# A change to a kernel

A Trainium2 kernel in Tile. Each change is traced through the code before it is run; then its result is given, and at the end why.

## The inputs

From the reference program:

~~~python
D_MODEL = 1024
BATCH = 1
SEQ = 1024
DEPTH = 2
CHUNK = 64
N_MIXERS = 2
N_RWKV = (DEPTH + 1) // 2
N_SSM = DEPTH // 2
RWKV_HEAD = 64
RWKV_HEADS = D_MODEL // RWKV_HEAD
DECAY_LORA = 64
AAA_LORA = 64
GATE_LORA = 160
GN_EPS = 64e-5
SSM_GROUP = 16
SSM_GROUPS = D_MODEL // SSM_GROUP
SSM_STATE = 64
D_FF = 4 * D_MODEL
DN_ALPHA = (2.0 * DEPTH) ** 0.25
DN_BETA = (8.0 * DEPTH) ** -0.25
LN_EPS = 1e-5
kernel_name = "rwkv7_s5_interleaved_deepnorm_trunk"
~~~

The reference program's inputs, by name, type and shape:

~~~text
x: float32 [1, 1024, 1024]
ln_g: float32 [4, 1024]
ln_b: float32 [4, 1024]
rw_mu: float32 [1, 6, 1024]
rw_w0: float32 [1, 1024]
rw_w1: float32 [1, 1024, 64]
rw_w2: float32 [1, 64, 1024]
rw_a0: float32 [1, 1024]
rw_a1: float32 [1, 1024, 64]
rw_a2: float32 [1, 64, 1024]
rw_g1: float32 [1, 1024, 160]
rw_g2: float32 [1, 160, 1024]
rw_k_k: float32 [1, 1024]
rw_k_a: float32 [1, 1024]
rw_r_k: float32 [1, 16, 64]
rw_wr: float32 [1, 1024, 1024]
rw_wk: float32 [1, 1024, 1024]
rw_wv: float32 [1, 1024, 1024]
rw_wo: float32 [1, 1024, 1024]
rw_lnx_g: float32 [1, 1024]
rw_lnx_b: float32 [1, 1024]
s5_a_re: float32 [1, 64, 64]
s5_a_im: float32 [1, 64, 64]
s5_log_dt: float32 [1, 64]
s5_b_re: float32 [1, 64, 64, 16]
s5_b_im: float32 [1, 64, 64, 16]
s5_c_re: float32 [1, 64, 16, 64]
s5_c_im: float32 [1, 64, 16, 64]
s5_d: float32 [1, 1024]
s5_w_glu: float32 [1, 1024, 2048]
mlp_w1: float32 [2, 1024, 4096]
mlp_w2: float32 [2, 4096, 1024]
~~~

## The kernel

This version passes the check below. Parts that the changes do not touch are left out, as marked.

~~~python
import math
from contextlib import ExitStack, contextmanager
import concourse.bass as bass
import concourse.tile as tile
from concourse import mybir
from concourse.masks import make_identity
F32 = mybir.dt.float32
F32R = mybir.dt.float32r
AF = mybir.ActivationFunctionType
ALU = mybir.AluOpType
AX = mybir.AxisListType
PSUM = bass.MemoryType.PSUM
DRAM = bass.MemoryType.DRAM
C = 1024
T = 1024
HT = 512
KT = 8
L = 64
KB2 = 2
INS1 = 12
INS2 = 13
VSH = (-1, 2, 2, 4, 64)
INS3 = 12
PACE = None
# ... lines 25 to 27 left out
LNG = (1, 3, 5)
LNT = (2, 5)
TB = 2
LN8R = 400000
MIXR = 100
W0B = 5
ARB = 5
GB = (2, 3, 4)
GV = True
AEN = (0, 0, 0, 0)
SEN = False
KBB = 2
KTB = 4
OB = 2
GTB = 1
LGB = 1
GWT = 'sq'
RK = (6000, 3000, 1000, 2500, 2000, 7000, 2600)
PB = 3
STB = 3
EB = (1, 1, 1, 1, (), 1)
GNG = (0, 0)
XM0 = False
G1L = True
WLG = (3, (), 0, 1)
STO = ()
STE = "scalar"
MIX0R = 1500
LNU = (6,)
VM = ((0, 1, 3), (1, 3))
DECAY = math.exp(-0.5)
ALPHA = math.sqrt(2.0)
GN_EPS = 64e-5
LN_EPS = 1e-5
PV = ["mu0", "mu1", "mu2", "mu3", "mu4", "mu5", "w0", "a0", "k_k", "k_a", "r_k",
      "g0", "g1", "g2", "g3", "b0", "b1", "b2", "b3", "d"]
def trunk(ctx, tc, A):
    nc = tc.nc
    V, S, G, PE, SP = nc.vector, nc.scalar, nc.gpsimd, nc.tensor, nc.sync
    cp = ctx.enter_context(tc.tile_pool(name="cp", bufs=1))
    dr = ctx.enter_context(tc.tile_pool(name="dr", bufs=1, space=DRAM))
    wp = ctx.enter_context(tc.tile_pool(name="wp", bufs=3))
    ap = ctx.enter_context(tc.tile_pool(name="ap", bufs=1))
    tp = ctx.enter_context(tc.tile_pool(name="tp", bufs=2))
    pd = ctx.enter_context(tc.tile_pool(name="pd", bufs=3, space=PSUM))
    pl = ctx.enter_context(tc.tile_pool(name="pl", bufs=1, space=PSUM))
    pa = ctx.enter_context(tc.tile_pool(name="pa", bufs=2, space=PSUM))
    pc = ctx.enter_context(tc.tile_pool(name="pc", bufs=2, space=PSUM))
    @contextmanager
    def rank(base):
        keep = tc.cur_priority
        tc.cur_priority = base
        yield
        tc.cur_priority = keep
    kctx = ctx.enter_context(ExitStack())
    kp = kctx.enter_context(tc.tile_pool(name="kp", bufs=1))
    ident = cp.tile([128, 128], F32, name="ident")
    make_identity(nc, ident)
    pv = cp.tile([128, len(PV), KT], F32, name="pv")
    SP.dma_start(pv, A["pv"])
    pvh = cp.tile([128, 2, KT], F32, name="pvh")
    V.tensor_scalar(pvh, pv[:, 6:8], 0.5, None, op0=ALU.mult)
    kam = cp.tile([128, KT], F32, name="kam")
    V.tensor_scalar(kam, pv[:, PV.index("k_a")], -1.0, 1.0, op0=ALU.mult, op1=ALU.add)
    half = cp.tile([128, 1], F32, name="half")
    V.memset(half, 0.5)
    mum = cp.tile([128, 6, KT], F32, name="mum")
    V.tensor_scalar(mum, pv[:, 0:6], -1.0, 1.0, op0=ALU.mult, op1=ALU.add)
    def vec(n, k):
        i = PV.index(n)
        return pv[:, i, k : k + 1]
    ones_c = cp.tile([128, 128], F32, name="ones_c")
    V.memset(ones_c, 1.0 / C)
    hsel = cp.tile([128, 2], F32, name="hsel")
# ... lines 102 to 104 left out
    rksel = cp.tile([128, KT, 2], F32, name="rksel")
# ... lines 106 to 109 left out
    cmask = kp.tile([128, 8, L], F32, name="cmask")
    V.memset(cmask, 1.0)
    V.memset(cmask[:, :, 0:1], 0.0)
    mhalf = cp.tile([128, 64], F32, name="mhalf")
    V.memset(mhalf, -0.5)
    esum = cp.tile([128, 8], F32, name="esum")
    V.tensor_reduce(esum, ident.rearrange("p (b u) -> p b u", u=16), axis=AX.X, op=ALU.add)
    emask = cp.tile([128, 2], F32, name="emask")
    V.tensor_reduce(emask, esum.rearrange("p (b e) -> p e b", e=2), axis=AX.X, op=ALU.add)
    amask = cp.tile([128, 1, 2, L], F32, name="amask")
    V.memset(amask, 1.0)
    for p0 in (0, 64):
        for j, base in ((0, -1), (1, 0)):
# ... lines 123 to 126 left out
            )
    def split(src, hi, lo, e=None):
        S.copy(hi, src)
        (e or V).tensor_sub(lo, src, hi.bitcast(F32))
    def turn(out, x, idt, upper):
        if upper:
            PE.matmul(out, x, idt, start=True, stop=True)
        else:
            PE.transpose(out, x, idt)
    nw = [0]
    low = {}
    def wload(src, kt, n, key=None):
        step = 512 // n
        out = []
        for k0 in range(0, kt, step):
            kept = low.get((key, k0)) if key else None
            raw = wp.tile([128, step, n], F32, tag="wraw", name="wraw", bufs=2)
            SP.dma_start(raw, src[:, k0 : k0 + step])
            hi = wp.tile([128, step, n], F32R, tag="whi", name="whi")
            lo = wp.tile([128, step, n], F32R, tag="wlo", name="wlo")
            nw[0] += 1
            if kept is not None:
                SP.dma_start(lo.bitcast(F32).rearrange("p k n -> p (k n)"), kept)
                S.copy(hi, raw)
            else:
                split(raw, hi, lo, G if nw[0] % WLG[0] in WLG[1] and WLG[2] <= nw[0] < WLG[3] else V)
                if key:
                    low[key, k0] = dr.tile([128, 512], F32, name=f"low{len(low)}")
                    SP.dma_start(low[key, k0], lo.bitcast(F32).rearrange("p k n -> p (k n)"))
            out += [(hi[:, k], lo[:, k]) for k in range(step)]
        return out
    bulk, hops = [], []
    ST = getattr(nc, STE)
    def mmb(p, w, x, **kw):
        bulk.append((PE.matmul(p, w, x, **kw).ins, x.shape[-1]))
    def mm3(p, whi, wlo, xh, xl, first, last):
        mmb(p, whi, xh, start=first, stop=False)
        mmb(p, whi, xl, start=False, stop=False)
        mmb(p, wlo, xh, start=False, stop=last)
    def pace(first, pauses, step):
        at, lim = 0, []
# ... lines 168 to 173 left out
        for ins, n in bulk:
            while j + 1 < len(lim) and lim[j + 1][0] <= done:
                j += 1
            if j >= 0 and done < at:
                tc.add_manual_dep(ins, lim[j][1], mybir.DependencyInfo(
                    mybir.DependencyClass.NoSync, mybir.DependencyReason.DATA), reason="pace")
            done += n
    def dense(p, w, xs):
        n = len(xs)
        for k in range(n):
            mm3(p, w[k][0], w[k][1], xs[k][0], xs[k][1], k == 0, k == n - 1)
    def optile(H, hl):
        if H == 1:
            return sp.tile([128, HT], F32R, tag="oB" + hl, name="oB" + hl, bufs=8)
        return ap.tile([128, HT], F32R, tag="oA" + hl, name="oA" + hl, bufs=8)
    def operand(src, H=0, e=None):
        h, l = optile(H, "h"), optile(H, "l")
        split(src, h, l, e)
        return h, l
    def psd():
        return pd.tile([128, HT], F32, tag="d", name="d")
    names = ["r", "k", "sg", "a", "g", "y"]
    scr = {n: dr.tile([C, T], F32, name="s_" + n) for n in names}
    scr["v"] = dr.tile([T, C], F32, name="s_v")
    carry_p = cp.tile([128, 3], F32, name="carry_p")
    pick = cp.tile([128, 2, 128], F32, name="pick")
    for j in range(2):
        V.tensor_copy(pick[:, j].rearrange("p (q n) -> p q n", q=4),
                      ident[:, 64 * j : 64 * j + 32].unsqueeze(1).broadcast_to([128, 4, 32]))
    def rwkv_proj(H):
        t0 = H * HT
        xs = []
        def wraw(nm, k0):
            w = wp.tile([128, 4, 128], F32, tag="wraw", name="wsc", bufs=2)
            SP.dma_start(w, A[nm][:, k0 : k0 + 4])
            return w
        first = []
        for k in range(KT):
            t = ap.tile([128, HT + 1], F32, tag="xs", name="xs", bufs=8)
# ... lines 213 to 220 left out
        def spare(tag, n, bufs, pool=kp):
            t = pool.tile([128, n, HT], F32R, tag=tag, name="oS", bufs=bufs)
            return [t[:, k] for k in range(n)]
        def spare0():
            t = spare("vsa", 2, 2) + spare("vsa", 2, 2)
            for _ in range(4):
                t += spare("kbt", 1, KTB)
            t += [stash[:, k, l] for k in (1, 2, 3) for l in range(2)]
            t += spare("o", 1, OB) + spare("o", 1, OB)
            return [(t[2 * k], t[2 * k + 1]) for k in range(KT)]
        def mixes(j, dst=None):
            for k in range(KT):
                m = tp.tile([128, HT], F32, tag="m", name="m")
# ... lines 234 to 236 left out
                else:
                    m2 = tp.tile([128, HT], F32, tag="ev", name="m2", bufs=3)
# ... lines 239 to 257 left out
        def scaled(nm, parts):
            p = psd()
            n = 128 // len(parts)
            for k0 in range(0, KT, 4):
                w = first.pop(0) if first else wraw(nm, k0)
                for q, m in enumerate(parts):
                    wq = w[:, :, q * n : q * n + n]
                    G.tensor_mul(wq, wq, m[:, k0 : k0 + 4].unsqueeze(2).broadcast_to([128, 4, n]))
                hi = wp.tile([128, 4, 128], F32R, tag="whi", name="whi")
                lo = wp.tile([128, 4, 128], F32R, tag="wlo", name="wlo")
                split(w, hi, lo)
                for k in range(4):
                    mm3(p, hi[:, k], lo[:, k], xo[k0 + k][0], xo[k0 + k][1], k0 + k == 0, k0 + k == KT - 1)
            return p
        def shifted(nm, ci, js):
            p1 = scaled(nm, [mum[:, j] for j in js])
            p2 = scaled(nm, [pv[:, j] for j in js])
            e = tp.tile([128, HT], F32, tag="ev", name="e2", bufs=3)
            S.copy(e, p2)
            hd = tp.tile([128, HT], F32, tag="ev", name="hd", bufs=3)
# ... lines 278 to 284 left out
        def half_sigmoid(t):
            S.activation(t, t, AF.Identity, bias=half, scale=0.5)
        hd = shifted("wa1", 0, (1, 4))
        S.activation(hd[0:64], hd[0:64], AF.Tanh)
        if H == 0:
            stash = ap.tile([128, 2 * KB2, 2, HT], F32R, tag="q", name="stash", bufs=1)
# ... lines 291 to 295 left out
        def gate_c():
            p = scaled("g1c", [mum[:, 5], pv[:, 5]])
            e = tp.tile([128, HT], F32, tag="ev", name="e2", bufs=3)
            S.copy(e, p)
            p = psd()
            PE.matmul(p, pick[:, 0], e, start=True, stop=False, skip_group_check=True)
            PE.matmul(p[:, 1:], pick[:, 1], e[:, 0 : HT - 1], start=False, stop=H == 0, skip_group_check=True)
            if H == 0:
                V.tensor_copy(carry_p[:, 2:3], e[:, HT - 1 :])
            else:
                PE.matmul(p[:, 0:1], pick[:, 1], carry_p[:, 2:3], start=False, stop=True, skip_group_check=True)
            hd = tp.tile([128, HT], F32, tag="ev", name="hd", bufs=3)
# ... lines 308 to 312 left out
        def gate_a():
            hd = shifted("g1a", 1, (5,))
            S.activation(hd, hd, AF.Tanh, scale=0.5)
            half_sigmoid(hd)
            split(hd, *gx)
        for f in ((gate_a, gate_c) if G1L else (gate_c, gate_a)):
            f()
        def store_out(out, n, e):
            (ST if out in STO else SP).dma_start(scr[out][n * 128 : (n + 1) * 128, t0 : t0 + HT], e)
        w2, wg = [None], [None, None]
        def rates(n):
# ... lines 324 to 330 left out
            for j, out in ((0, "sg"), (1, "a")):
                e = tp.tile([128, HT], F32, tag="ev", name="ev", bufs=3)
# ... lines 333 to 335 left out
        def gate(n):
            if n % 4 == 0:
                wg[0] = wload(A["g2a"][:, n // 4], 4, 128, f"g2a{n}")
                rawb = wp.tile([128, 512], F32, tag="wraw", name="w2raw", bufs=2)
                SP.dma_start(rawb, A["g2b"][:, n * 128 : n * 128 + 512])
                wg[1] = wp.tile([128, 512], F32R, tag="whi", name="w2st")
# ... lines 342 to 347 left out
            e = tp.tile([128, HT], F32, tag="ev", name="ev", bufs=3)
            S.copy(e, p)
            store_out("g", n, e)
        def square(wn, out, xm, n):
            p = psd()
            dense(p, wload(A[wn][n], KT, 128, f"{wn}{n}"), xm)
            e = tp.tile([128, HT], F32, tag="ev", name="ev", bufs=3)
            S.copy(e, p)
            store_out(out, n, e)
# ... lines 357 to 386 left out
        for cb in range(4):
# ... lines 388 to 400 left out
            for h in range(2):
                e = tp.tile([128, 2, 256], F32, tag="ev", name="evv", bufs=3)
# ... lines 403 to 409 left out
    NC, NP = 4, 4
# ... lines 411 to 415 left out
    def elem(m):
        D = Unit()
        D.m, D.H, D.q, D.t0 = m, m // 4, m % 2, (m // 2) * 256
        D.KB, D.AR, D.o, D.vsa = [], [], {}, {}
        D.bo = kp.tile([128, NC, NP], F32, tag="bo", name="bo", bufs=3)
        D.PL = kp.tile([128, NC, NP], F32, tag="PL", name="PL", bufs=3)
        for j in range(2):
            n0 = 4 * D.q + 2 * j
            ld = {}
            for nm in ("k", "sg", "a", "r"):
                t = kp.tile([128, 512], F32, tag="ld" + nm, name="ld" + nm, bufs=EB[3] if nm in EB[4] else 1)
# ... lines 427 to 430 left out
            def v3(t):
                return t.rearrange("p (c l) -> p c l", l=L)
            def per(i):
                return slice(256 * i, 256 * i + 256)
            def ci(t):
                return t[:, :, 2 * j : 2 * j + 2].rearrange("p c i -> p i c")
            sq = kp.tile([128, HT], F32, tag="sq", name="sq", bufs=EB[0])
            kk = kp.tile([128, HT], F32, tag="kk", name="kk", bufs=EB[1])
# ... lines 439 to 441 left out
            ps = pa.tile([128, HT], F32, tag="a", name="pss")
            for tt in range(4):
                PE.matmul(ps[:, tt * 2 : tt * 2 + 2], sq[:, tt * 128 : (tt + 1) * 128], hsel, start=True, stop=True)
            rn = kp.tile([128, 8], F32, tag="rn", name="rn", bufs=2)
# ... lines 446 to 449 left out
            pn = pa.tile([128, HT], F32, tag="a", name="pn")
# ... lines 451 to 454 left out
            E = kp.tile([128, 8, L + 1], F32, tag="E", name="E", bufs=EB[5])
# ... lines 456 to 459 left out
            kf = kp.tile([128, HT], F32, tag="kf", name="kf", bufs=EB[2])
# ... lines 461 to 464 left out
            ar = kp.tile([128, 8, 2, L], F32, tag="AR", name="AR", bufs=ARB)
            kb = kp.tile([128, 8, 2, L], F32, tag="KB", name="KB", bufs=KBB)
# ... lines 467 to 474 left out
            pb = pa.tile([128, HT], F32, tag="a", name="pb")
# ... lines 476 to 484 left out
    def amat(D):
        shp = [128, 2, NC, NP, 2, L]
        if D.m in (1, 3, 5):
            at = ap.tile(shp, F32, tag="q", name="AT2", bufs=1)
        else:
            at = kp.tile(shp, F32, tag="AT", name="AT", bufs=1)
        D.at = at
        for j in range(2):
            for c2 in range(2):
                pp = [pa.tile([128, 2, 2, 128], F32, tag="a", name="pA") for h in range(2)]
# ... lines 495 to 504 left out
    def kbtrans(D):
        D.kbt = {}
        for j in range(2):
            for c2 in range(2):
                p = pc.tile([128, 2, 2, 128], F32, tag="c", name="pT")
                for cc in range(2):
                    for i in range(2):
                        PE.transpose(p[:, cc, i], D.KB[j][:, 4 * i + 2 * c2 + cc].rearrange("p j l -> p (j l)"), ident)
                t = kp.tile([128, 2, 2, 128], F32, tag="kbt", name="kbt", bufs=KTB)
                S.copy(t, p)
                D.kbt[j, c2] = t
    def invert(D):
        at = D.at
        xa = kp.tile([128, 32, 32], F32, tag="xa", name="xa", bufs=1)
        x1 = kp.tile([128, 2, 16, 32], F32, tag="x1", name="x1", bufs=1)
        tmp = x1[:, 0].rearrange("p u j -> p (u j)")
        blk = x1[:, 1]
        xh = pl.tile([128, HT], F32, tag="l", name="xh")
        xv = xh.rearrange("p (t j) -> p t j", t=32)
        xt = kp.tile([128, 16, L], F32, tag="XT", name="XT", bufs=2)
# ... lines 525 to 545 left out
        pv1 = pl2 = pl.tile([128, HT], F32, tag="l", name="pv1").rearrange("p (u j) -> p u j", u=16)
# ... lines 547 to 568 left out
    def pct(name):
        return pc.tile([128, HT], F32, tag="c", name=name)[:, 0:256].rearrange("p (i v) -> p i v", i=NP)
    def chain(D, half):
        q, AR, at, xt = D.q, D.AR, D.at, D.xt
        if half == 0:
            hops.append([])
        vsa = kp.tile([128, 2, 2, NP, 64], F32, tag="vsa", name="vsa", bufs=2)
# ... lines 576 to 581 left out
        if st is None:
            st = kp.tile([128, NP, 64], F32, tag="st", name="st", bufs=STB)
            V.memset(st, 0.0)
        o = kp.tile([128, 2, NP, 64], F32, tag="o", name="o", bufs=OB)
        for cl in range(2):
            c = 2 * half + cl
            hop = []
            def arc(i, k):
                return AR[i // 2][:, 4 * (i % 2) + c, k]
# ... lines 591 to 595 left out
            R = o[:, cl]
# ... lines 597 to 606 left out
            stn = kp.tile([128, NP, 64], F32, tag="st", name="st", bufs=STB)
# ... lines 608 to 620 left out
    def gnorm(D, half):
        def gwt(shape, name):
            if D.m < 4:
                return tp.tile(shape, F32, tag="la", name=name, bufs=2)
            return kp.tile(shape, F32, tag=GWT, name=name, bufs=1)
        q, o, vsa = D.q, D.o[half], D.vsa[half]
        t0 = D.t0 + half * 128
        og = o.rearrange("p c i v -> p (c i) v")
        bc = [128, 8, 64]
        sm = kp.tile([128, 8], F32, tag="sm", name="sm", bufs=2)
        V.tensor_reduce(sm, og, axis=AX.X, op=ALU.add)
        V.tensor_scalar(sm, sm, 1.0 / 64, None, op0=ALU.mult)
        (G if GNG[0] else V).tensor_sub(og, og, sm.unsqueeze(2).broadcast_to(bc))
        sq = gwt([128, 8, 64], "osq")
        S.activation(sq, og, AF.Square)
        vr = kp.tile([128, 8], F32, tag="sm", name="vr", bufs=2)
        V.tensor_reduce(vr, sq, axis=AX.X, op=ALU.add)
        V.tensor_scalar(vr, vr, 1.0 / 64, GN_EPS, op0=ALU.mult, op1=ALU.add)
        G.tensor_tensor(vr, vr, mhalf[:, 0:8], op=ALU.pow)
        (G if GNG[1] else V).tensor_mul(og, og, vr.unsqueeze(2).broadcast_to(bc))
        vt = gwt([128, 2, NP, 64], "vt")
        if half == 0:
            D.lg = kp.tile([128, 2, 256], F32, tag="lg", name="lg", bufs=LGB)
            for h in range(2):
                for j in range(2):
                    fs = slice(q * 512 + h * 256, q * 512 + h * 256 + 256)
                    SP.dma_start(D.lg[64 * (1 - h) : 64 * (1 - h) + 64, j], A["lnx"][j : j + 1, fs].broadcast_to([64, 256]))
        lg = D.lg
        for h in range(2):
            hs = slice(64 * (1 - h), 64 * (1 - h) + 64)
            G.tensor_mul(vt[hs], vsa[hs, :, h],
                         D.bo[hs, 2 * half : 2 * half + 2].unsqueeze(3).broadcast_to([64, 2, NP, 64]))
        o2 = o.rearrange("p c i v -> p c (i v)")
        v2 = vt.rearrange("p c i v -> p c (i v)")
        G.tensor_add(v2, v2, lg[:, 1:2].broadcast_to([128, 2, 256]))
        G.tensor_mul(o2, o2, lg[:, 0:1].broadcast_to([128, 2, 256]))
        G.tensor_add(o, o, vt)
        rows = slice(q * 512, q * 512 + 512)
        gt = kp.tile([128, NP, 128], F32, tag="gt", name="gt", bufs=GTB)
        SP.dma_start(gt, scr["g"][rows, t0 : t0 + 128].rearrange("(i p) t -> p i t", p=128))
        p = pc.tile([128, HT], F32, tag="c", name="py").rearrange("p (u h c l) -> p u h c l", u=2, h=2, c=2)
        for u in range(2):
            for c in range(2):
                PE.transpose(p[:, u, :, c], o[:, c, 2 * u : 2 * u + 2].rearrange("p i v -> p (i v)"), ident)
        V.tensor_mul(gt, gt, p.rearrange("p u h c l -> p (u h) (c l)"))
        SP.dma_start(scr["y"][rows, t0 : t0 + 128].rearrange("(i p) t -> p i t", p=128), gt)
    def run(gen):
        for _ in gen:
            pass
# ... lines 670 to 721 left out
    def htile(H):
        if H == 0:
            return ap.tile([128, HT + 1], F32, tag="xs", name="hA", bufs=8)[:, 0:HT]
        return sp.tile([128, HT], F32, tag="hB", name="hB", bufs=8)
    def layer_norm(h, gi, H, split_out=True):
        g, b = f"g{gi}", f"b{gi}"
        def lt(name, tag="la"):
            return tp.tile([128, HT], F32, tag=tag, name=name, bufs=2)
        def plt(name):
            return pl.tile([128, HT], F32, tag="l", name=name)
        a, b2 = lt("sa"), lt("sb")
        G.tensor_add(a, h[0], h[1])
        G.tensor_add(a, a, h[2])
        V.tensor_add(b2, h[3], h[4])
        for t in h[5:7]:
            V.tensor_add(b2, b2, t)
        V.tensor_add(a, a, b2)
        pm = plt("pm")
        PE.matmul(pm, ones_c, a, start=True, stop=False)
        PE.matmul(pm, ones_c, h[7], start=False, stop=True)
        for t in h:
            V.tensor_sub(t, t, pm)
        sa = [lt("sq0"), lt("sq1")]
        for k, t in enumerate(h):
            if k < 2:
                S.activation(sa[k], t, AF.Square)
            else:
                q = lt("sq", "m")
                S.activation(q, t, AF.Square)
                (G if k % 2 else V).tensor_add(sa[k % 2], sa[k % 2], q)
        pq = plt("pq")
        for t in range(4):
            for j in range(2):
                PE.matmul(pq[:, t : t + 1], sa[j][:, t * 128 : (t + 1) * 128], ones_c[:, 0:1], start=j == 0, stop=j == 1)
        rs = tp.tile([128, 4], F32, tag="rs", name="rs")
        V.tensor_scalar(rs, pq[:, 0:4], LN_EPS, None, op0=ALU.add)
        G.tensor_tensor(rs, rs, mhalf[:, 0:4], op=ALU.pow)
        rb = lt("rb").rearrange("p (t n) -> p t n", t=4)
        S.copy(rb, rs.unsqueeze(2).broadcast_to([128, 4, 128]))
        pr = plt("pr")
        for t in range(4):
            PE.transpose(pr[:, t * 128 : (t + 1) * 128], rb[:, t], ident)
        ops = []
        for k, t in enumerate(h):
            V.tensor_mul(t, t, pr)
            S.activation(t, t, AF.Identity, bias=vec(b, k), scale=vec(g, k))
            if split_out:
                ops.append(operand(t, H, G if k in LNG else V))
        return ops
    def last_norm(h, gi, c):
        g, b = f"g{gi}", f"b{gi}"
        HW = HT // 2
        cs = slice(HW * c, HW * c + HW)
        hc = [t[:, cs] for t in h]
        ab = tp.tile([128, 2, HW], F32, tag="la", name="sab", bufs=2)
# ... lines 777 to 781 left out
        pm = pl.tile([128, HT], F32, tag="l", name="pm")[:, 0:HW]
# ... lines 783 to 785 left out
        sab = tp.tile([128, 2, HW], F32, tag="la", name="sq01", bufs=2)
        for k, t in enumerate(hc):
# ... lines 788 to 790 left out
            else:
                q = tp.tile([128, HT], F32, tag="m", name="sq")[:, 0:HW]
                S.activation(q, t, AF.Square)
                (G if k in LNT else V).tensor_add(sab[:, int(k in LNT)], sab[:, int(k in LNT)], q)
        pq = pl.tile([128, HT], F32, tag="l", name="pq")
# ... lines 796 to 798 left out
        rs = tp.tile([128, 4], F32, tag="rs", name="rs")[:, 0:2]
        V.tensor_scalar(rs, pq[:, 0:2], LN_EPS, None, op0=ALU.add)
        G.tensor_tensor(rs, rs, mhalf[:, 0:2], op=ALU.pow)
        rb = tp.tile([128, 4, 128], F32, tag="la", name="rb", bufs=2)
        S.copy(rb[:, 0:2], rs.unsqueeze(2).broadcast_to([128, 2, 128]))
        pr = pl.tile([128, HT], F32, tag="l", name="pr")
# ... lines 805 to 813 left out
    def yload(H):
        ys = []
        for k in range(KT):
            y = tp.tile([128, HT], F32, tag="m", name="yl")
            SP.dma_start(y, scr["y"][k * 128 : (k + 1) * 128, H * HT : (H + 1) * HT])
            ys.append(operand(y, H))
        return ys
    def wo(H):
        t0 = H * HT
        ys = yload(H)
        hs = []
        for n in range(KT):
            p = psd()
            dense(p, wload(A["wo"][n], KT, 128), ys)
            h = htile(H)
            SP.dma_start(h, A["xT"][n * 128 : (n + 1) * 128, t0 : t0 + HT])
            V.scalar_tensor_tensor(h, h, ALPHA, p, op0=ALU.mult, op1=ALU.add)
            hs.append(h)
        return hs
    def mlp(i, H, h, xo):
        nb = 32 // KB2
        nw = 512 // KB2
        qs = {}
        def up(b):
            qs[b] = []
            for n in range(KB2):
                p = psd()
                dense(p, wload(A["mw1"][i, b * KB2 + n], KT, 128), xo)
                r = tp.tile([128, HT], F32, tag="ev", name="rl", bufs=3)
                S.activation(r, p, AF.Relu)
                G.tensor_mul(r, r, r)
                qt = qbuf[:, n + KB2 * (b % 2)]
                split(r, qt[:, 0], qt[:, 1])
                qs[b].append((qt[:, 0], qt[:, 1]))
        def down(b, cs=slice(0, HT)):
            for n2 in range(C // nw):
                w = wload(A["mw2"][i, b, n2], KB2, nw)
                for n in range(nw // 128):
                    p = psd()[:, cs]
                    dense(p, [(x[:, n * 128 : (n + 1) * 128], y[:, n * 128 : (n + 1) * 128]) for x, y in w],
                          [(x[:, cs], y[:, cs]) for x, y in qs[b]])
                    z = h[n2 * (nw // 128) + n][:, cs]
                    if b == 0:
                        V.scalar_tensor_tensor(z, z, ALPHA, p, op0=ALU.mult, op1=ALU.add)
                    else:
                        V.tensor_add(z, z, p)
        up(0)
        last = TB if i == 1 and H == 1 else 0
        for b in range(nb - last):
            if b + 1 < nb:
                up(b + 1)
            down(b)
            yield
        if last:
            for b in range(nb - last + 1, nb):
                up(b)
            for c in range(2):
                for b in range(nb - last, nb):
                    down(b, slice(256 * c, 256 * c + 256))
                yield
    def glu(H, h):
        ys = yload(H)
        for n in range(KT):
            p1, p2 = psd(), psd()
            dense(p2, wload(A["glu"][KT + n], KT, 128), ys)
            s = tp.tile([128, HT], F32, tag="ev", name="sgl", bufs=3)
            S.activation(s, p2, AF.Tanh, scale=0.5)
            G.tensor_scalar(s, s, 0.5, 0.5, op0=ALU.mult, op1=ALU.add)
            dense(p1, wload(A["glu"][n], KT, 128), ys)
            V.tensor_mul(s, s, p1)
            V.scalar_tensor_tensor(h[n], h[n], ALPHA, s, op0=ALU.mult, op1=ALU.add)
    SL = 8
    NSC = HT // SL
    tT = dr.tile([KT, 128, 2, 512], F32, name="tT")
    tB = dr.tile([KT, 128, 4, 2, 128], F32, name="tB")
    tC = dr.tile([KT, 128, 4, 2, 128], F32, name="tC")
    def s5_tables():
        n = [0]
        def t32():
            n[0] += 1
            return pp.tile([128, 32], F32, name=f"q{n[0]}")
        pw = pp.tile([128, 9, 2, 32], F32, name="pw")
# ... lines 896 to 904 left out
        MG = 12582912.0
# ... lines 906 to 912 left out
        V.tensor_scalar(th, th, 0.5, None, op0=ALU.mult)
# ... lines 914 to 916 left out
        V.tensor_scalar(cs, cs, math.pi, None, op0=ALU.min)
# ... lines 918 to 920 left out
        V.tensor_scalar(tq, tq, 2.0, None, op0=ALU.mult)
# ... lines 922 to 962 left out
        kpad = pp.tile([128, 16, 16, 4], F32, name="kpad")
        G.memset(kpad, 0.0)
        for f in range(KT):
            gs = slice(4 * f, 4 * f + 4)
            bc = pp.tile([128, 2, 2, 4, 16], F32, tag="bc", name="bc", bufs=1)
            SP.dma_start(bc, A["s5bc"][f])
            bb = pp.tile([128, 2, 4, 16], F32, tag="bb", name="bb", bufs=1)
            tw = pp.tile([128, 4, 9, 16], F32, tag="tw", name="tw", bufs=1)
# ... lines 971 to 979 left out
            ca = pp.tile([128, 4, 2, 9, 16], F32, tag="ca", name="ca", bufs=1)
            bp = pp.tile([128, 4, 2, 8, 16], F32, tag="bp", name="bp", bufs=1)
            def expand(out, src, npow, neg):
                sh4 = [128, 4, npow, 16]
                pr_ = pw[:, 0:npow, 0, gs].rearrange("p j g -> p g j").unsqueeze(3).broadcast_to(sh4)
                pi_ = pw[:, 0:npow, 1, gs].rearrange("p j g -> p g j").unsqueeze(3).broadcast_to(sh4)
                sr = src[0].unsqueeze(2).broadcast_to(sh4)
                si = src[1].unsqueeze(2).broadcast_to(sh4)
                w = tw[:, :, 0:npow]
                G.tensor_mul(out[0], pr_, sr)
                V.tensor_mul(w, pi_, si)
                V.tensor_sub(out[0], out[0], w)
                G.tensor_mul(out[1], pr_, si)
                V.tensor_mul(w, pi_, sr)
                V.tensor_add(out[1], out[1], w)
                if neg:
                    V.tensor_scalar(out[1], out[1], -1.0, None, op0=ALU.mult)
            expand((ca[:, :, 0], ca[:, :, 1]), (bc[:, 1, 0], bc[:, 1, 1]), 9, True)
            expand((bp[:, :, 0], bp[:, :, 1]), (bb[:, 0], bb[:, 1]), 8, False)
            SP.dma_start(tC[f], ca[:, :, :, 1:9].rearrange("p g r t c -> p g r (t c)"))
            p = pa.tile([128, 4, 128], F32, tag="a", name="pk")
            for g2 in range(4):
# ... lines 1002 to 1006 left out
            for par in range(2):
                ps_ = slice(64 * par, 64 * par + 16)
                S.copy(kpad[ps_, 8:].rearrange("p t c g -> p g (t c)"), p[ps_])
            tv = tT[f].rearrange("(s c) two n -> two c s n", c=16)
            for par in range(2):
                src = kpad[64 * par : 64 * par + 16, 1:9].rearrange("p t c g -> p (t c g)")
                SP.dma_start(tv[par], bass.AP(src.tensor, src.offset, [src.ap[0], (64, SL), src.ap[1]]))
            bs = pp.tile([128, 4, 2, 128], F32, tag="bs", name="bs", bufs=1)
            for hf in range(2):
                p = pa.tile([128, 2, 2, 128], F32, tag="a", name="pb2")
# ... lines 1017 to 1022 left out
    def s5(H, h):
        hb = s5p.tile([128, 32, 2, NSC + 1], F32, tag="hb", name="hb", bufs=1)
        if H == 0:
            V.memset(hb[:, :, :, 0:1], 0.0)
        else:
            V.tensor_copy(hb[:, :, :, 0], carry[0])
        ug = []
        for f2 in range(4):
            u1 = s5p.tile([128, 8, SL, 16], F32, tag="u1", name="u1", bufs=2)
            for s2 in range(2):
                p = pa.tile([128, 4, 128], F32, tag="a", name="pu1")
                for j in range(2):
                    src = h[2 * f2 + j].rearrange("p (c s) -> p c s", s=SL)
                    for s in range(4):
                        turn(p[64 * j : 64 * j + 64, s], src[:, :, SL - 1 - 4 * s2 - s], ident, j)
                S.copy(u1[:, :, 4 * s2 : 4 * s2 + 4].rearrange("p g s c -> p s g c"),
                       p.rearrange("p s (g c) -> p s g c", g=8))
            for j in range(2):
                f = 2 * f2 + j
                ps_ = slice(64 * j, 64 * j + 64)
                p = pc.tile([128, HT], F32, tag="c", name="pu2").rearrange("p (g n) -> p g n", g=8)
                for g in range(8):
                    PE.transpose(p[:, g], u1[ps_, g].rearrange("p s c -> p (s c)"), ident[ps_, ps_])
                u = s5p.tile([128, 8, NSC], F32, tag="ug", name="ug", bufs=8)
                S.copy(u, p)
                ug.append(u)
                tb = s5p.tile([128, 4, 2, 128], F32, tag="tab", name="tb", bufs=4)
                SP.dma_start(tb, tB[f])
                p = pa.tile([128, 4, 2, NSC], F32, tag="a", name="pbu")
                for g2 in range(4):
                    for ri in range(2):
                        for par in range(2):
                            qs = slice(64 * par, 64 * par + 64)
                            PE.matmul(p[qs, g2, ri], tb[:, g2, ri, qs], u[:, 2 * g2 + par], start=True, stop=True)
                S.copy(hb[:, 4 * f : 4 * f + 4, :, 1:], p)
        def advance(dst, src, l):
            n = len(range(*dst.indices(NSC + 1)))
            for e, g0, g1 in ((V, 0, 16), (G, 16, 32)) if n > 16 else ((V, 0, 32),):
                shp = [128, g1 - g0, 2, n]
                t1, t2 = (s5p.tile([128, 1024], F32, tag="u1", name=nm, bufs=2)[:, 0 : (g1 - g0) * 2 * n].rearrange(
                    "p (g r n) -> p g r n", g=g1 - g0, r=2) for nm in ("t1", "t2"))
                x = hb[:, g0:g1, :, src]
                e.tensor_mul(t1, x, aw[:, l, g0:g1].unsqueeze(3).broadcast_to(shp))
                for ri in range(2):
                    e.tensor_mul(t2[:, :, ri], x[:, :, 1 - ri],
                                 bw[:, l, g0:g1, ri : ri + 1].broadcast_to([128, g1 - g0, n]))
                e.tensor_add(t1, t1, t2)
                y = hb[:, g0:g1, :, dst]
                e.tensor_add(y, y, t1)
# ... lines 1072 to 1079 left out
        if H == 0:
            carry[0] = sp.tile([128, 32, 2], F32, tag="cy", name="cy", bufs=1)
            V.tensor_copy(carry[0], hb[:, :, :, NSC])
        for f2 in range(4):
            y1 = s5p.tile([128, SL, 4, 2, 16], F32, tag="u1", name="y1", bufs=2)
            tabs = []
            for f in (2 * f2, 2 * f2 + 1):
                tt = s5p.tile([128, 2, 512], F32, tag="tab", name="tt", bufs=4)
                SP.dma_start(tt, tT[f])
                tcm = s5p.tile([128, 4, 2, 128], F32, tag="tab", name="tcm", bufs=4)
                SP.dma_start(tcm, tC[f])
                tabs.append((f, tt.rearrange("p two (n g) -> p two g n", g=4), tcm))
            for par in range(2):
                qs = slice(64 * par, 64 * par + 64)
                p = pc.tile([128, HT], F32, tag="c", name="py").rearrange("p (g n) -> p g n", g=4)
                for g2 in range(4):
                    for j, (f, tv, tcm) in enumerate(tabs):
                        PE.matmul(p[64 * j : 64 * j + 64, g2], ug[f][:, 2 * g2 + par], tv[:, par, g2],
                                  start=g2 == 0, stop=False, skip_group_check=True)
                for g2 in range(4):
                    for ri in range(2):
                        for j, (f, tv, tcm) in enumerate(tabs):
                            PE.matmul(p[64 * j : 64 * j + 64, g2], hb[qs, 4 * f + g2, ri, 0:NSC], tcm[qs, g2, ri],
                                      start=False, stop=ri == 1, skip_group_check=True)
                S.copy(y1[:, :, :, par].rearrange("p t g c -> p g t c"), p.rearrange("p g (t c) -> p g t c", t=SL))
            for j in range(2):
                f = 2 * f2 + j
                js = slice(64 * j, 64 * j + 64)
                p = pa.tile([128, SL, NSC], F32, tag="a", name="pyt")
                for t in range(SL):
                    PE.transpose(p[:, t], y1[js, t].rearrange("p g r c -> p (g r c)"), ident[js, js])
                y = s5p.tile([128, HT], F32, tag="yg", name="yg", bufs=1)
                V.scalar_tensor_tensor(y.rearrange("p (c t) -> p t c", t=SL), h[f].rearrange("p (c t) -> p t c", t=SL),
                                       vec("d", f), p, op0=ALU.mult, op1=ALU.add)
                S.activation(y, y, AF.Gelu_apprx_tanh)
                SP.dma_start(scr["y"][f * 128 : (f + 1) * 128, H * HT : (H + 1) * HT], y)
    def store(H, h):
        for k in range(KT):
            SP.dma_start(A["out"][k * 128 : (k + 1) * 128, H * HT : (H + 1) * HT], h[k])
    core()
    kctx.close()
    sp = ctx.enter_context(tc.tile_pool(name="sp", bufs=1))
    aw = sp.tile([128, 4, 32, 2], F32, name="aw")
    bw = sp.tile([128, 4, 32, 2], F32, name="bw")
    qbuf = ap.tile([128, 2 * KB2, 2, HT], F32R, tag="q", name="qbuf", bufs=1)
    tc.cur_priority = 200000
    hA, xo = first_out
# ... lines 1127 to 1129 left out
    hB = wo(1)
# ... lines 1131 to 1133 left out
    with tc.tile_pool(name="pp", bufs=1) as pp:
        with rank(S5R):
            s5_tables()
    s5p = ctx.enter_context(tc.tile_pool(name="s5p", bufs=1))
    with rank(99000):
        layer_norm(hA, 1, 0, False)
    with rank(99300):
        s5(0, hA)
    mb = mlp(0, 1, hB, xoB)
    for _ in range(INS3):
# ... lines 1144 to 1148 left out
    with rank(99000):
        layer_norm(hB, 1, 1, False)
    with rank(99400):
        s5(1, hB)
    ma = mlp(1, 0, hA, xo)
    for _ in range(INS2):
# ... lines 1155 to 1181 left out
    def blocks(w, n, kt=KT):
        return w.reshape(kt, 128, w.shape[1] // n, n).transpose(2, 1, 0, 3)
    for nm in ("wr", "wk"):
        out[nm] = blocks(g["rw_" + nm][0], 128)
    def gperm(w):
        return w.reshape(-1, 2, 2, 2, 2, 64)[:, :, :, :, ::-1].transpose(0, 1, 2, 4, 3, 5).reshape(-1, C)
    out["wo"] = blocks(gperm(g["rw_wo"][0].T).T, 128)
    def hperm(w):
        return w.reshape(-1, 2, 4, 2, 64).transpose(0, 1, 3, 2, 4).reshape(-1, C)
# ... lines 1191 to 1204 left out
    def states(a):
        return a.reshape((32, 2, 64) + a.shape[2:]).transpose((1, 2, 0) + tuple(range(3, a.ndim + 1))).reshape((128, 32) + a.shape[2:])
# ... lines 1207 to 1209 left out
    bc = np.stack([np.stack([states(g["s5_b_re"][0]), states(g["s5_b_im"][0])]),
                   np.stack([states(g["s5_c_re"][0].transpose(0, 2, 1)), states(g["s5_c_im"][0].transpose(0, 2, 1))])])
    out["s5bc"] = bc.reshape(2, 2, 128, KT, 4, 16).transpose(3, 2, 0, 1, 4, 5)
    return {n: np.ascontiguousarray(a) for n, a in out.items()}
def kernel(**inputs):
# ... lines 1215 to 1219 left out
    aps = {n[3:-5]: nc.dram_tensor(n, a.shape, mybir.dt.from_np(a.dtype), kind="ExternalInput").ap()
           for n, a in arrays.items()}
    aps["out"] = nc.dram_tensor("out_0_dram", (C, T), F32, kind="ExternalOutput").ap()
# ... lines 1223 to 1227 left out
~~~

## The check

Each version is built for the chip and then run in the instruction-level simulator with its race detector on. The run must end, and the outputs must be finite and agree with the reference within bounds. A version can fail by a data race, a semaphore race, a deadlock, NaN or inf, wrong values, a read of memory that it has not written, or a refusal by the build. The simulator fills memory that was never written with NaN and refuses most reads of bytes that still belong to an earlier tile. Tile gives a tile its slot at its first write; tiles of one tag take their slots in the order in which the code first writes them, while other ready work may be reordered; a deadlock over slots is found when the kernel is built. The race detector takes semaphore waits and drains, with what follows from them, as order. Queue order serves between TensorE's matmuls and transposes, except in the row-tile case below; on another engine it does not order a compute instruction's write after an earlier compute instruction's read, whatever the distance. It also counts as data races, when nothing orders them, two engines on one PSUM bank and 32-partition quadrant, reads included; two matmuls from different row tiles of one tiling mode into one bank and quadrant; and two Pool instructions in which different Q7 cores both read or both write the same 16 partitions, the cores being counted from each operand's start partition. A wait on an engine's compute instruction covers its earlier compute instructions. Most reads of SBUF or PSUM bytes last written under another tensor's name are refused, padding included.

## Change 1, to the kernel above

~~~diff
--- before.py
+++ after.py
@@ -28,6 +28,8 @@
 LNG = (1, 3, 5)
 LNT = (2, 5)
 TB = 2
+TBF = 4
+UF = 4
 LN8R = 400000
 MIXR = 100
 W0B = 5
@@ -196,10 +198,6 @@
     scr = {n: dr.tile([C, T], F32, name="s_" + n) for n in names}
     scr["v"] = dr.tile([T, C], F32, name="s_v")
     carry_p = cp.tile([128, 3], F32, name="carry_p")
-    pick = cp.tile([128, 2, 128], F32, name="pick")
-    for j in range(2):
-        V.tensor_copy(pick[:, j].rearrange("p (q n) -> p q n", q=4),
-                      ident[:, 64 * j : 64 * j + 32].unsqueeze(1).broadcast_to([128, 4, 32]))
     def rwkv_proj(H):
         t0 = H * HT
         xs = []
@@ -209,7 +207,7 @@
             return w
         first = []
         for k in range(KT):
-            t = ap.tile([128, HT + 1], F32, tag="xs", name="xs", bufs=8)
+            t = ap.tile([128, HT + 1], F32, tag="xs", name="xs", bufs=9)
             if H == 0:
                 V.memset(t[:, 0:1], 0.0)
                 SP.dma_start(t[:, 1:], A["xT"][k * 128 : (k + 1) * 128, 0:HT])
@@ -297,6 +295,10 @@
             p = scaled("g1c", [mum[:, 5], pv[:, 5]])
             e = tp.tile([128, HT], F32, tag="ev", name="e2", bufs=3)
             S.copy(e, p)
+            pick = wp.tile([128, 2, 128], F32, tag="wraw", name="pick", bufs=2)
+            for j in range(2):
+                V.tensor_copy(pick[:, j].rearrange("p (q n) -> p q n", q=4),
+                              ident[:, 64 * j : 64 * j + 32].unsqueeze(1).broadcast_to([128, 4, 32]))
             p = psd()
             PE.matmul(p, pick[:, 0], e, start=True, stop=False, skip_group_check=True)
             PE.matmul(p[:, 1:], pick[:, 1], e[:, 0 : HT - 1], start=False, stop=H == 0, skip_group_check=True)
@@ -721,9 +723,9 @@
             gnorm(last, 1)
     def htile(H):
         if H == 0:
-            return ap.tile([128, HT + 1], F32, tag="xs", name="hA", bufs=8)[:, 0:HT]
-        return sp.tile([128, HT], F32, tag="hB", name="hB", bufs=8)
-    def layer_norm(h, gi, H, split_out=True):
+            return ap.tile([128, HT + 1], F32, tag="xs", name="hA", bufs=9)[:, 0:HT]
+        return sp.tile([128, HT], F32, tag="hB", name="hB", bufs=9)
+    def layer_norm(h, gi, H, split_out=True, steps=False):
         g, b = f"g{gi}", f"b{gi}"
         def lt(name, tag="la"):
             return tp.tile([128, HT], F32, tag=tag, name=name, bufs=2)
@@ -764,6 +766,12 @@
         ops = []
         for k, t in enumerate(h):
             V.tensor_mul(t, t, pr)
+            if steps:
+                h[k] = htile(H)
+                S.activation(h[k].rearrange("p (s c) -> p s c", s=SL), t.rearrange("p (c s) -> p s c", s=SL),
+                             AF.Identity, bias=vec(b, k), scale=vec(g, k))
+                SP.dma_start(tH[H, k], h[k])
+                continue
             S.activation(t, t, AF.Identity, bias=vec(b, k), scale=vec(g, k))
             if split_out:
                 ops.append(operand(t, H, G if k in LNG else V))
@@ -872,7 +880,13 @@
                     down(b, slice(256 * c, 256 * c + 256))
                 yield
     def glu(H, h):
-        ys = yload(H)
+        ys = []
+        for k in range(KT):
+            y = tp.tile([128, HT], F32, tag="m", name="yl")
+            SP.dma_start(y, tY[H, k])
+            V.scalar_tensor_tensor(y, h[k], vec("d", k), y, op0=ALU.mult, op1=ALU.add)
+            S.activation(y, y, AF.Gelu_apprx_tanh)
+            ys.append(operand(y, H))
         for n in range(KT):
             p1, p2 = psd(), psd()
             dense(p2, wload(A["glu"][KT + n], KT, 128), ys)
@@ -881,10 +895,15 @@
             G.tensor_scalar(s, s, 0.5, 0.5, op0=ALU.mult, op1=ALU.add)
             dense(p1, wload(A["glu"][n], KT, 128), ys)
             V.tensor_mul(s, s, p1)
-            V.scalar_tensor_tensor(h[n], h[n], ALPHA, s, op0=ALU.mult, op1=ALU.add)
+            z = htile(H)
+            V.scalar_tensor_tensor(z.rearrange("p (c s) -> p s c", s=SL), h[n].rearrange("p (s c) -> p s c", s=SL), ALPHA,
+                                   s.rearrange("p (s c) -> p s c", s=SL), op0=ALU.mult, op1=ALU.add)
+            h[n] = z
     SL = 8
     NSC = HT // SL
-    tT = dr.tile([KT, 128, 2, 512], F32, name="tT")
+    tT = dr.tile([128, 2, KT, 4, 128], F32, name="tT")
+    tH = dr.tile([2, KT, 128, HT], F32, name="tH")
+    tY = dr.tile([2, KT, 128, HT], F32, name="tY")
     tB = dr.tile([KT, 128, 4, 2, 128], F32, name="tB")
     tC = dr.tile([KT, 128, 4, 2, 128], F32, name="tC")
     def s5_tables():
@@ -960,7 +979,10 @@
         V.tensor_mul(tq, nr, li)
         V.tensor_sub(ci, ci, tq)
         V.tensor_mul(ci, ci, den)
-        kpad = pp.tile([128, 16, 16, 4], F32, name="kpad")
+        pwr = pp.tile([128, 8, 2, 32], F32, name="pwr")
+        for j in range(8):
+            S.copy(pwr[:, j], pw[:, 7 - j])
+        kpad = pp.tile([128, TBF, 4, 16, 16], F32, name="kpad")
         G.memset(kpad, 0.0)
         for f in range(KT):
             gs = slice(4 * f, 4 * f + 4)
@@ -979,7 +1001,7 @@
             V.tensor_add(bb[:, 1], bb[:, 1], w3)
             ca = pp.tile([128, 4, 2, 9, 16], F32, tag="ca", name="ca", bufs=1)
             bp = pp.tile([128, 4, 2, 8, 16], F32, tag="bp", name="bp", bufs=1)
-            def expand(out, src, npow, neg):
+            def expand(out, src, pw, npow, neg):
                 sh4 = [128, 4, npow, 16]
                 pr_ = pw[:, 0:npow, 0, gs].rearrange("p j g -> p g j").unsqueeze(3).broadcast_to(sh4)
                 pi_ = pw[:, 0:npow, 1, gs].rearrange("p j g -> p g j").unsqueeze(3).broadcast_to(sh4)
@@ -994,8 +1016,8 @@
                 V.tensor_add(out[1], out[1], w)
                 if neg:
                     V.tensor_scalar(out[1], out[1], -1.0, None, op0=ALU.mult)
-            expand((ca[:, :, 0], ca[:, :, 1]), (bc[:, 1, 0], bc[:, 1, 1]), 9, True)
-            expand((bp[:, :, 0], bp[:, :, 1]), (bb[:, 0], bb[:, 1]), 8, False)
+            expand((ca[:, :, 0], ca[:, :, 1]), (bc[:, 1, 0], bc[:, 1, 1]), pw, 9, True)
+            expand((bp[:, :, 0], bp[:, :, 1]), (bb[:, 0], bb[:, 1]), pwr, 8, False)
             SP.dma_start(tC[f], ca[:, :, :, 1:9].rearrange("p g r t c -> p g r (t c)"))
             p = pa.tile([128, 4, 128], F32, tag="a", name="pk")
             for g2 in range(4):
@@ -1006,11 +1028,13 @@
                                   ca[ps_, g2, ri, 0:8].rearrange("p t c -> p (t c)"), start=ri == 0, stop=ri == 1)
             for par in range(2):
                 ps_ = slice(64 * par, 64 * par + 16)
-                S.copy(kpad[ps_, 8:].rearrange("p t c g -> p g (t c)"), p[ps_])
-            tv = tT[f].rearrange("(s c) two n -> two c s n", c=16)
-            for par in range(2):
-                src = kpad[64 * par : 64 * par + 16, 1:9].rearrange("p t c g -> p (t c g)")
-                SP.dma_start(tv[par], bass.AP(src.tensor, src.offset, [src.ap[0], (64, SL), src.ap[1]]))
+                S.copy(kpad[ps_, f % TBF, :, 8:].rearrange("p g t c -> p g (t c)"), p[ps_])
+            if f % TBF == TBF - 1:
+                for par in range(2):
+                    for s in range(SL):
+                        SP.dma_start(
+                            tT[16 * s : 16 * s + 16, par, f - TBF + 1 : f + 1].rearrange("c f g n -> c (f g) n"),
+                            kpad[64 * par : 64 * par + 16, :, :, 8 - s : 16 - s].rearrange("c f g t e -> c (f g) (t e)"))
             bs = pp.tile([128, 4, 2, 128], F32, tag="bs", name="bs", bufs=1)
             for hf in range(2):
                 p = pa.tile([128, 2, 2, 128], F32, tag="a", name="pb2")
@@ -1027,34 +1051,22 @@
         else:
             V.tensor_copy(hb[:, :, :, 0], carry[0])
         ug = []
-        for f2 in range(4):
-            u1 = s5p.tile([128, 8, SL, 16], F32, tag="u1", name="u1", bufs=2)
-            for s2 in range(2):
-                p = pa.tile([128, 4, 128], F32, tag="a", name="pu1")
-                for j in range(2):
-                    src = h[2 * f2 + j].rearrange("p (c s) -> p c s", s=SL)
-                    for s in range(4):
-                        turn(p[64 * j : 64 * j + 64, s], src[:, :, SL - 1 - 4 * s2 - s], ident, j)
-                S.copy(u1[:, :, 4 * s2 : 4 * s2 + 4].rearrange("p g s c -> p s g c"),
-                       p.rearrange("p s (g c) -> p s g c", g=8))
-            for j in range(2):
-                f = 2 * f2 + j
-                ps_ = slice(64 * j, 64 * j + 64)
-                p = pc.tile([128, HT], F32, tag="c", name="pu2").rearrange("p (g n) -> p g n", g=8)
-                for g in range(8):
-                    PE.transpose(p[:, g], u1[ps_, g].rearrange("p s c -> p (s c)"), ident[ps_, ps_])
-                u = s5p.tile([128, 8, NSC], F32, tag="ug", name="ug", bufs=8)
-                S.copy(u, p)
-                ug.append(u)
-                tb = s5p.tile([128, 4, 2, 128], F32, tag="tab", name="tb", bufs=4)
-                SP.dma_start(tb, tB[f])
-                p = pa.tile([128, 4, 2, NSC], F32, tag="a", name="pbu")
-                for g2 in range(4):
-                    for ri in range(2):
-                        for par in range(2):
-                            qs = slice(64 * par, 64 * par + 64)
-                            PE.matmul(p[qs, g2, ri], tb[:, g2, ri, qs], u[:, 2 * g2 + par], start=True, stop=True)
-                S.copy(hb[:, 4 * f : 4 * f + 4, :, 1:], p)
+        for f in range(KT):
+            if f % UF == 0:
+                u = s5p.tile([128, 8 * UF, NSC], F32, tag="ug", name="ug", bufs=KT // UF)
+                for s in range(SL):
+                    SP.dma_start(u[16 * s : 16 * s + 16],
+                                 tH[H, f : f + UF, :, NSC * s : NSC * s + NSC].rearrange("f (g c) n -> c (f g) n", g=8))
+            ug.append(u[:, 8 * (f % UF) : 8 * (f % UF) + 8])
+            tb = s5p.tile([128, 4, 2, 128], F32, tag="tab", name="tb", bufs=4)
+            SP.dma_start(tb, tB[f])
+            p = pa.tile([128, 4, 2, NSC], F32, tag="a", name="pbu")
+            for g2 in range(4):
+                for ri in range(2):
+                    for par in range(2):
+                        qs = slice(64 * par, 64 * par + 64)
+                        PE.matmul(p[qs, g2, ri], tb[:, g2, ri, qs], ug[f][:, 2 * g2 + par], start=True, stop=True)
+            S.copy(hb[:, 4 * f : 4 * f + 4, :, 1:], p)
         def advance(dst, src, l):
             n = len(range(*dst.indices(NSC + 1)))
             for e, g0, g1 in ((V, 0, 16), (G, 16, 32)) if n > 16 else ((V, 0, 32),):
@@ -1081,38 +1093,33 @@
             carry[0] = sp.tile([128, 32, 2], F32, tag="cy", name="cy", bufs=1)
             V.tensor_copy(carry[0], hb[:, :, :, NSC])
         for f2 in range(4):
-            y1 = s5p.tile([128, SL, 4, 2, 16], F32, tag="u1", name="y1", bufs=2)
             tabs = []
             for f in (2 * f2, 2 * f2 + 1):
-                tt = s5p.tile([128, 2, 512], F32, tag="tab", name="tt", bufs=4)
-                SP.dma_start(tt, tT[f])
+                tt = s5p.tile([128, 2, 4, 128], F32, tag="tab", name="tt", bufs=4)
+                SP.dma_start(tt, tT[:, :, f])
                 tcm = s5p.tile([128, 4, 2, 128], F32, tag="tab", name="tcm", bufs=4)
                 SP.dma_start(tcm, tC[f])
-                tabs.append((f, tt.rearrange("p two (n g) -> p two g n", g=4), tcm))
-            for par in range(2):
-                qs = slice(64 * par, 64 * par + 64)
-                p = pc.tile([128, HT], F32, tag="c", name="py").rearrange("p (g n) -> p g n", g=4)
+                tabs.append((f, tt, tcm))
+            pp = [r.tile([128, HT], F32, tag=t, name="py").rearrange("p (f g n) -> p f g n", f=2, g=4)
+                  for r, t in ((pc, "c"), (pa, "a"))]
+            for j, (f, tt, tcm) in enumerate(tabs):
                 for g2 in range(4):
-                    for j, (f, tv, tcm) in enumerate(tabs):
-                        PE.matmul(p[64 * j : 64 * j + 64, g2], ug[f][:, 2 * g2 + par], tv[:, par, g2],
-                                  start=g2 == 0, stop=False, skip_group_check=True)
+                    for par in range(2):
+                        PE.matmul(pp[par][:, j, g2], tt[:, par, g2], ug[f][:, 2 * g2 + par],
+                                  start=j == 0 and g2 == 0, stop=False, skip_group_check=True)
+            for j, (f, tt, tcm) in enumerate(tabs):
                 for g2 in range(4):
                     for ri in range(2):
-                        for j, (f, tv, tcm) in enumerate(tabs):
-                            PE.matmul(p[64 * j : 64 * j + 64, g2], hb[qs, 4 * f + g2, ri, 0:NSC], tcm[qs, g2, ri],
+                        for par in range(2):
+                            qs = slice(64 * par, 64 * par + 64)
+                            PE.matmul(pp[par][:, j, g2], tcm[qs, g2, ri], hb[qs, 4 * f + g2, ri, 0:NSC],
                                       start=False, stop=ri == 1, skip_group_check=True)
-                S.copy(y1[:, :, :, par].rearrange("p t g c -> p g t c"), p.rearrange("p g (t c) -> p g t c", t=SL))
-            for j in range(2):
-                f = 2 * f2 + j
-                js = slice(64 * j, 64 * j + 64)
-                p = pa.tile([128, SL, NSC], F32, tag="a", name="pyt")
-                for t in range(SL):
-                    PE.transpose(p[:, t], y1[js, t].rearrange("p g r c -> p (g r c)"), ident[js, js])
-                y = s5p.tile([128, HT], F32, tag="yg", name="yg", bufs=1)
-                V.scalar_tensor_tensor(y.rearrange("p (c t) -> p t c", t=SL), h[f].rearrange("p (c t) -> p t c", t=SL),
-                                       vec("d", f), p, op0=ALU.mult, op1=ALU.add)
-                S.activation(y, y, AF.Gelu_apprx_tanh)
-                SP.dma_start(scr["y"][f * 128 : (f + 1) * 128, H * HT : (H + 1) * HT], y)
+            y = s5p.tile([128, 16, NSC], F32, tag="u1", name="yg", bufs=2)
+            for par in range(2):
+                S.copy(y.rearrange("p (f g r) n -> p r f g n", f=2, r=2)[:, par], pp[par])
+            for s in range(SL):
+                SP.dma_start(tY[H, 2 * f2 : 2 * f2 + 2, :, NSC * s : NSC * s + NSC].rearrange("f (g c) n -> c (f g) n", g=8),
+                             y[16 * s : 16 * s + 16])
     def store(H, h):
         for k in range(KT):
             SP.dma_start(A["out"][k * 128 : (k + 1) * 128, H * HT : (H + 1) * HT], h[k])
@@ -1136,7 +1143,7 @@
             s5_tables()
     s5p = ctx.enter_context(tc.tile_pool(name="s5p", bufs=1))
     with rank(99000):
-        layer_norm(hA, 1, 0, False)
+        layer_norm(hA, 1, 0, False, True)
     with rank(99300):
         s5(0, hA)
     mb = mlp(0, 1, hB, xoB)
@@ -1147,7 +1154,7 @@
         xo = layer_norm(hA, 2, 0)
     run(mb)
     with rank(99000):
-        layer_norm(hB, 1, 1, False)
+        layer_norm(hB, 1, 1, False, True)
     with rank(99400):
         s5(1, hB)
     ma = mlp(1, 0, hA, xo)
~~~

### Trace

1. Hunks in diff order.
- `TBF = 4`, `UF = 4` are added.
- `pick` leaves `cp`; it is rebuilt in `gate_c` under tag "wraw" (2 slots).
- Tags "xs" and "hB" go from 8 to 9 slots.
- `layer_norm(steps=True)` writes a fresh `htile` with columns (s c) and stores it to DRAM `tH`.
- `glu` loads `tY`, adds `d*h`, applies Gelu, and writes a fresh `htile` back in (c s) order.
- `tT` becomes [128,2,8,4,128]; `tH` and `tY` are new.
- `pwr` holds reversed powers; `kpad` becomes [128,4,4,16,16]; `expand` takes the power table; `tT` is stored every fourth f.
- The first `s5` loop loads `u` from `tH`, with no transposes.
- The output loop swaps matmul operands into two PSUM tiles ("c", "a") and stores to `tY` from a "u1" tile.
- Both `layer_norm(…, 1, …)` calls pass `steps`.

2. Can `pick` stall tag "wraw"? Its first write follows the two `wsc` tiles of `scaled("g1c")`, which are freed by `split`, and `split` needs nothing from `pick`. Its readers are the `gate_c` matmuls, which need `e` and a "d" bank, both fed by earlier work. Size is 1 KiB, under the 2 KiB slot. The two copies fill `pick[:, 0]` and `pick[:, 1]` before any read. The list `first` could hold "wraw" slots, but with `G1L` two `shifted` calls precede and `first.pop(0)` drains it; how it is filled is left out.

3. Do 9 slots carry the out-of-place norm? For H=0, `hA` holds 8 "xs" slots. At k=0 the new `h[0]` takes slot 9 and reads old `t`; that activation is the last reader of old `h[0]`, so the slot frees. k=1 takes it, and so on to k=7, with 8 live at the end. `h[k] = htile(H)` mutates the caller's list, while `enumerate` has already fetched old `t` for that k. In `glu`, `z` for n=0 takes the spare; old `h[0]` was last read by the `d` instruction (earlier loop) and by the `z` instruction itself. The chain has no cycle. The x tiles of `rwkv_proj(1)` share "xs"; their interleaving in `core` is left out, and they only gain a slot.

4. Layout of `u`. Activation: out column s*64+c gets in column c*8+s, so time is 8c+s. The load writes `u[16s+c, (f g), n] = tH[H, f, 16g+c, 64s+n]`. "(f g)" merges: f steps 128 rows, g steps 16 rows × 8. Eight DMAs cover partitions 0–127 and all 32×64 columns. Old `u` had partition (s', c) with s' = 7 − step (`SL - 1 - 4 * s2 - s`); new `u` has s = step. Old `bp` row s' used power s' = 7 − step; new `bp` row s uses `pwr[:, s] = pw[:, 7 - s]`. These agree. `bp` feeds `tB` and possibly `pk` in lines left out; the printed `pk` line shows only `ca` with powers 0:8. Each DMA moves 16×32 runs of 256 B, far under the descriptor limit. "ug": 2 slots × 8 KiB equals the old 8 × 2 KiB; both tiles of `s5(0)` are released by its output matmuls before `s5(1)` needs them.

5. The Toeplitz table. Old row s' read `kpad` t = 1+s'+t', which is lag t' − step at t = 8 + t' − step. New row s reads `8 - s : 16 - s`, index 8 − s + t'. For s=0 that is 8..15, lags 0..7; for s=7 it is 1..8, seven zeros from `G.memset(kpad, 0.0)` then lag 0. These agree. Slots f%4 = 0..3 are written at f=0..3 and stored at f=3 into `tT[…, 0:4]`; f=4..7 overwrite columns 8: only, after Tile orders them behind those DMA reads, and are stored at f=7 into 4:8. All 128×2×8 entries of `tT` are written. The SBUF pattern merges (f g) at step 256 and (t e) as 128 contiguous elements inside the partition.

6. PSUM in the output loop. Each `pp[par]` is one bank, [128, 2, 4, 64]. Only (j=0, g2=0) has `start=True`, with M=128, so all four quadrants are cleared. The Trainium skill, PSUM — Partial Sum Buffer, gives this idiom: first_mm on the first matmul only, later groups in disjoint columns find clear bits and overwrite. Seven further regions overwrite; the `tcm` matmuls then add twice per region. Row tiles: `pp[0]` receives K=64 matmuls from rows 0–63 only, `pp[1]` from rows 64–127 only, in separate live tiles and so separate banks. The K=128 matmuls belong to another tiling mode. Output partition is (t, c_out), column n. The local name `pp` does not touch `s5_tables`. `s5` holds one "c" and one "a" tile of two each and frees them at the `S.copy`.

7. Layout of `y` and `tY`. `y[:, f*8 + g2*2 + par]` gets `pp[par][:, f, g2]`, group 2*g2+par, as in `ug[f][:, 2 * g2 + par]`. Two copies fill all 16×64 columns. The store puts partition 16s+c into `tY[H, f, 16g+c, 64s+n]`, the same (s c) order as the new `h[k]`, so `d*h + y` aligns elementwise. f2=0..3 cover f=0..7. `dense` keeps columns; `z` is written through "p (c s) -> p s c", restoring time order for `layer_norm(hA, 2, 0)`. "u1": `t1`, `t2` are released before four `y` tiles rotate; 4 KiB each as before. `glu`'s place after `s5` is in lines left out; the old `yload` needed the same order.

8. Space. Permanent changes per partition: `pick` −1024 B; "xs" +1 slot of 513×4 = 2052 B plus padding; "hB" +2048 B in `sp`, opened after `kctx.close()`. In the `core` phase the net is about +1 KiB. In `pp`: `kpad` grows from 16×16×4×4 = 4096 B to 16384 B, `pwr` adds 2048 B, so +14 KiB, plus 3 KiB permanent. `pp` closes before `s5p` opens. `s5p` old: `hb` 32×2×65×4 = 16640, "u1" 8192, "ug" 16384, "tab" 16384, "yg" 2048, total 59648 B; new 57600 B, net +1 KiB with the permanent growth. Printed `pp` tiles new: `pw` 2304, `kpad` 16384, `pwr` 2048, `bc` 1024, `bb` 512, `tw` 2304, `ca` 4608, `bp` 4096, `bs` 4096, total 37376 B, plus `t32` tiles of 128 B each. That lies about 20 KiB under `s5p`, so the `pp` phase fits wherever the `s5p` phase does. The full total cannot be formed, since `kp` tiles are partly left out; the two +1 KiB peaks stay unconfirmed.

9. Removed blocks: the "pu1", "pu2", "pyt" transposes and the `scr["y"]` stores of `s5`. Their orderings served only those tiles. The DRAM round trips through `tH`, `tY`, `tT` are pool tiles whose writes precede their reads in code, so Tile places the waits. New operands: DMAs touch SBUF and DRAM only, without casts; the two SBUF inputs of each new VectorE instruction start at partition 0.

10. No printed line leads to a failure. The riskiest new access is the single-start accumulation into `pp[par]`, closed by `start=j == 0 and g2 == 0` on a 128-partition output and by one bank per `par`. The remaining risks are a space refusal at about +1 KiB and an unseen use of `bp` in the `pk` matmul. The version is expected to pass.

Verdict before the run: it passes the check (chance of passing: 70 in 100).

### Result

The version passed the check. It also gave the right result on a Trainium2 chip.

## Why change 1 passed

A near version failed with a data race:

~~~text
PsumBankConflict: PSUM bank conflict (core 0): PE WRITE(py_13779) and the earlier PE WRITE(py_13779) both use PSUM bank 7, partitions 0-31, and nothing orders them: the earlier instruction is PE instruction #7207 and engine PE is only synchronized with PE instructions through #7191. PSUM collision: two Tensor Engine matmuls from different row tiles (stationary operands at SBUF partitions 0 and 64, tiling mode 64x128) write the same PSUM bank quadrant (partitions 0-127 and 0-127) without ordering. The PE array runs different row tiles of one tiling mode concurrently; on trn2 this is NRT error 1004 (PSUM_COLLISION) at 4 or more fp32 columns per matmul and silently wrong sums at 1-2 columns.
[cut]
~~~

From that version to this one:

~~~diff
--- before.py
+++ after.py
@@ -1093,25 +1093,32 @@
             carry[0] = sp.tile([128, 32, 2], F32, tag="cy", name="cy", bufs=1)
             V.tensor_copy(carry[0], hb[:, :, :, NSC])
-        for f in range(KT):
-            tt = s5p.tile([128, 2, 4, 128], F32, tag="tab", name="tt", bufs=4)
-            SP.dma_start(tt, tT[:, :, f])
-            tcm = s5p.tile([128, 4, 2, 128], F32, tag="tab", name="tcm", bufs=4)
-            SP.dma_start(tcm, tC[f])
-            ring, tag = ((pc, "c"), (pa, "a"))[f % 2]
-            p = ring.tile([128, HT], F32, tag=tag, name="py").rearrange("p (g n) -> p g n", g=8)
-            for g in range(8):
-                PE.matmul(p[:, g], tt[:, g % 2, g // 2], ug[f][:, g], start=g == 0, stop=False, skip_group_check=True)
-            for g in range(8):
-                qs = slice(64 * (g % 2), 64 * (g % 2) + 64)
-                for ri in range(2):
-                    PE.matmul(p[:, g], tcm[qs, g // 2, ri], hb[qs, 4 * f + g // 2, ri, 0:NSC],
-                              start=False, stop=ri == 1, skip_group_check=True)
-            if f % 2 == 0:
-                y = s5p.tile([128, 16, NSC], F32, tag="u1", name="yg", bufs=2)
-            S.copy(y[:, 8 * (f % 2) : 8 * (f % 2) + 8], p)
-            if f % 2:
-                for s in range(SL):
-                    SP.dma_start(tY[H, f - 1 : f + 1, :, NSC * s : NSC * s + NSC].rearrange("f (g c) n -> c (f g) n", g=8),
-                                 y[16 * s : 16 * s + 16])
+        for f2 in range(4):
+            tabs = []
+            for f in (2 * f2, 2 * f2 + 1):
+                tt = s5p.tile([128, 2, 4, 128], F32, tag="tab", name="tt", bufs=4)
+                SP.dma_start(tt, tT[:, :, f])
+                tcm = s5p.tile([128, 4, 2, 128], F32, tag="tab", name="tcm", bufs=4)
+                SP.dma_start(tcm, tC[f])
+                tabs.append((f, tt, tcm))
+            pp = [r.tile([128, HT], F32, tag=t, name="py").rearrange("p (f g n) -> p f g n", f=2, g=4)
+                  for r, t in ((pc, "c"), (pa, "a"))]
+            for j, (f, tt, tcm) in enumerate(tabs):
+                for g2 in range(4):
+                    for par in range(2):
+                        PE.matmul(pp[par][:, j, g2], tt[:, par, g2], ug[f][:, 2 * g2 + par],
+                                  start=j == 0 and g2 == 0, stop=False, skip_group_check=True)
+            for j, (f, tt, tcm) in enumerate(tabs):
+                for g2 in range(4):
+                    for ri in range(2):
+                        for par in range(2):
+                            qs = slice(64 * par, 64 * par + 64)
+                            PE.matmul(pp[par][:, j, g2], tcm[qs, g2, ri], hb[qs, 4 * f + g2, ri, 0:NSC],
+                                      start=False, stop=ri == 1, skip_group_check=True)
+            y = s5p.tile([128, 16, NSC], F32, tag="u1", name="yg", bufs=2)
+            for par in range(2):
+                S.copy(y.rearrange("p (f g r) n -> p r f g n", f=2, r=2)[:, par], pp[par])
+            for s in range(SL):
+                SP.dma_start(tY[H, 2 * f2 : 2 * f2 + 2, :, NSC * s : NSC * s + NSC].rearrange("f (g c) n -> c (f g) n", g=8),
+                             y[16 * s : 16 * s + 16])
     def store(H, h):
         for k in range(KT):
~~~

The easiest place to break is the second matmul loop of the `s5` output stage. `tcm[qs, g2, ri]` is a 64-row stationary operand starting at partition 0 or 64, so `par` picks the row tile, and every output spans partitions 0–127.

The Trainium skill, PSUM — Partial Sum Buffer, states that different row tiles cannot use one bank at the same time and that software must keep them apart. The check likewise grants queue order on TensorE except between matmuls from different row tiles of one tiling mode into one bank and quadrant.

The protecting line is `pp = [r.tile([128, HT], ...) for r, t in ((pc, "c"), (pa, "a"))]`, together with the output `pp[par][:, j, g2]`. Each row tile has its own live tile, and therefore its own bank.

The near version had one `p` per f, with `qs = slice(64 * (g % 2), ...)` and output `p[:, g]`. Even and odd g alternated row tiles into one bank at disjoint columns. The message matches: two PE writes to `py_13779`, bank 7, stationary operands at partitions 0 and 64, mode 64x128. It does not name g; the pair is likely an even g and an odd g of that loop. At 64 columns per matmul, message and skill page both give error 1004; no chip run of that version is shown. The kernel before the change also took one "py" tile per `par`.

The trace in hindsight. Step 6 decided it: `pp[0]` takes K=64 matmuls from rows 0–63 only and `pp[1]` from rows 64–127 only, in separate banks, which is what the near version lacked.

Steps 2 (`first`), 3 (`core`), 4 (`bp` in `pk`), 7 (the place of `glu`) and 8 (the space total) rested on left-out lines. The successful build settles the two +1 KiB peaks and the slot rotation at 9 buffers. The correct values, in the simulator and on the chip, settle the use of `bp` and the single-start accumulation.

To carry over. When swapping matmul operands or regrouping outputs leaves 64-row stationary operands at partitions 0 and 64 with outputs on the same partitions, check that each row tile writes its own PSUM tile; disjoint columns of one bank do not separate them.
